# A change to a kernel

A Trainium2 kernel in Tile. Each change is traced through the code before it is run; then its result is given, and at the end why.

## The inputs

From the reference program:

~~~python
D_MODEL = 1024
BATCH = 1
SEQ = 512
DEPTH = 2
DEC_BATCH = 8
DEC_SEQ = 1
PAST_LEN = 2048
PAGE_SIZE = 128
N_A_LAYERS = DEPTH // 2
N_B_LAYERS = DEPTH - N_A_LAYERS
POOL_WINDOWS = (2, 4, 8, 16)
N_POOL_GROUPS = len(POOL_WINDOWS)
POOL_GROUP = D_MODEL // N_POOL_GROUPS
POOL_BUF = max(POOL_WINDOWS) - 1
HEAD_DIM = 64
N_HEADS = D_MODEL // HEAD_DIM
N_KV_HEADS = 4
GROUP = N_HEADS // N_KV_HEADS
KV_DIM = N_KV_HEADS * HEAD_DIM
WINDOW = 128
BLOCK = WINDOW
ROT_DIM = HEAD_DIM // 4
ROPE_THETA = 500000.0
D_FF = 2816
EPS = 1e-5
kernel_name = 'yoco_pool_swa_sink_macaron_step'
_drawn_inputs = setup_inputs
def setup_inputs(seed: int = 0) -> dict:
    key = jax.random.key(seed)
    ks = jax.random.split(key, 20)
    f32 = jnp.float32
    wb = min(WINDOW, PAST_LEN)
    nrm = lambda k, s, sc: jax.random.normal(k, s, f32) * sc
    return {
        'x_prompt': nrm(ks[0], (BATCH, SEQ, D_MODEL), 1.0),
        'x_sample': nrm(ks[1], (DEC_BATCH, DEC_SEQ, D_MODEL), 1.0),
        'state_pool': nrm(ks[2], (N_A_LAYERS, DEC_BATCH, POOL_BUF, D_MODEL), 1.0),
        'cache_k_win': nrm(ks[3], (DEC_BATCH, wb, N_KV_HEADS, HEAD_DIM), 1.0),
        'cache_v_win': nrm(ks[4], (DEC_BATCH, wb, N_KV_HEADS, HEAD_DIM), 1.0),
        'norm_g': 1.0 + nrm(ks[5], (DEPTH, 3, D_MODEL), 0.05),
        'ffn_w_gate': nrm(ks[6], (DEPTH, 2, D_MODEL, D_FF), D_MODEL ** -0.5),
        'ffn_w_up': nrm(ks[7], (DEPTH, 2, D_MODEL, D_FF), D_MODEL ** -0.5),
        'ffn_w_down': nrm(ks[8], (DEPTH, 2, D_FF, D_MODEL), D_FF ** -0.5),
        'pool_w': nrm(ks[9], (N_A_LAYERS, N_POOL_GROUPS, POOL_GROUP, POOL_GROUP), POOL_GROUP ** -0.5),
        'pool_scale': 1.0 + nrm(ks[10], (N_A_LAYERS, D_MODEL), 0.1),
        'kv_norm_g': 1.0 + nrm(ks[11], (D_MODEL,), 0.05),
        'w_kv': nrm(ks[12], (D_MODEL, 2 * KV_DIM), D_MODEL ** -0.5),
        'w_q': nrm(ks[13], (N_B_LAYERS, D_MODEL, N_HEADS * HEAD_DIM), D_MODEL ** -0.5),
        'w_o': nrm(ks[14], (N_B_LAYERS, N_HEADS * HEAD_DIM, D_MODEL), (N_HEADS * HEAD_DIM) ** -0.5),
        'attn_sinks': nrm(ks[15], (N_B_LAYERS, N_HEADS), 0.5),
        'final_norm_g': 1.0 + nrm(ks[16], (D_MODEL,), 0.05),
    }
def setup_inputs(seed=0):
    import zlib
    import numpy as np
    out = dict(_drawn_inputs(seed))
    spreads = {}
    factors = {'attn_sinks': 8.0}
    for name, (base, spread) in spreads.items():
        noise = np.random.default_rng([zlib.crc32(name.encode()), seed]).standard_normal(out[name].shape)
        drawn = base * np.exp(spread * noise) if base else spread * noise
        out[name] = __import__('jax').numpy.asarray(drawn.astype(out[name].dtype))
    for name, factor in factors.items():
        out[name] = (out[name] * factor).astype(out[name].dtype)
    return out
~~~

## The kernel

This version passes the check below. Parts that the changes do not touch are left out, as marked.

~~~python
import math
from contextlib import ExitStack
import numpy as np
import concourse.bass as bass
import concourse.tile as tile
from concourse import mybir
from concourse.masks import make_identity
from concourse._compat import with_exitstack
F32 = mybir.dt.float32
F32R = mybir.dt.float32r
I32 = mybir.dt.int32
AF = mybir.ActivationFunctionType
ALU = mybir.AluOpType
AX = mybir.AxisListType
P = 128
D = 1024
KT = 8
FF = 2816
SP = 512
NS = 8
TOK = SP + NS
TW = TOK + NS
H = TOK // 2
PARTS = (8, 8, 6)
NH = 3
FIRST = 264
NPL = (4, 3, 2, 3)
SEVEN = {(0, 1), (1, 1), (2, 1), (3, 1)}
HD = 64
NB = SP // P
WINS = (2, 4, 8, 16)
EPS = 1e-5
PAST = 2048
NEG = -1.0e30
C_MASK = 0
C_COS = C_MASK + 512
C_SIN = C_COS + TOK
C_SEL = C_SIN + TOK
C_AB = C_SEL + 32
C_CG = C_AB + 2
C_SG = C_CG + TOK
C_END = C_SG + TOK
B_G = 0
B_S = 512
B_T = 520
B_W = 776
PLAN = """
q6 q7 z0 e3 S0 l0 q8 l1 X0 C0 z1 q9 r1 S1 e4 S2 q10 T0 X1 q11 q12 X2 t0 C1 L0 e5 S3 V0 z2 z3 T1
X3 q13 v0 q14 C2 T2 S4 e6 S5 X4 t1 C3 X5 C4 q15 V1 t2 v1 T3 S6 T4 e7 X6 11 r2 t3 C5 C6 S7 V2 t4
V3 v2 v3 10 T5 X7 z4 t5 T6 C7 t6 V4 S8 V5 X8 w0 v4 T7 C8 S9 V6 z5 X9 w1 z6 S10 X10 w2 h0 t7 T8
v5 z7 V7 h1 v6 12 S11 C9 13 t8 v7 X11 C10 w3 T9 V8 h2 20 S12 X12 T10 l2 t9 w4 C11 h3 v8 t10 V9
S13 v9 30 X13 h4 w5 T11 40 V10 v10 S14 C12 41 T12 C13 t11 s1 V11 s3 s2 s0 X14 t12 o0 o1 T13 v11
w6 S15 X15 t13 w7 l3 s4 o2 V12 C14 v12 w8 h5 V13 T14 o3 w9 t14 C15 o4 w10 v13 V14 h6 T15 o5 s6
w11 o6 t15 s5 v14 V15 v15 w12 h7 o7 s7
"""
GATHERS = ((0, 1), (2, 3), (4, 5, 6, 7))
ON_ACT = (2, 1, 1, 0, 1, 2, 2, 1, 0, 2, 0, 2, 0, 0, 1, 0)
ON_POOL = (0, 0, 0, 1, 0, 0, 1, 0, 0, 1, 2, 2, 2, 2, 0, 2)
FILL_T = (0, 0, 0, 0, 0, 0, 2, 1, 0, 0, 1, 0, 0, 0, 0, 0)
FILL_V = (0, 0, 1, 0, 2, 0, 1, 0, 2, 0, 0, 0, 0, 0, 0, 0)
# ... lines 61 to 101 left out
def rows(raw):
    return raw.rearrange("p k c -> p (k c)").rearrange("p (r k c) -> p r k c", r=2, k=KT)
class Weights:
    def __init__(self, nc, rawp, splp, chunks_ahead, ahead):
        self.nc, self.rawp, self.splp = nc, rawp, splp
        self.ca, self.ahead = chunks_ahead, ahead
        self.chunks, self.items = [], []
        self.nl = self.na = self.ns = self.ng = 0
        self.late = None
        self.slow = set()
        self.stop = 10**9
        self.pin = lambda ins: ins
    def chunk(self, *dmas):
        self.chunks.append([list(dmas), None, None])
        return len(self.chunks) - 1
    def piece(self, ch, view):
        self.items.append([ch, view, None])
    def home(self, ch, view, dst):
        self.items.append([ch, view, dst])
    def last(self):
        if self.late is not None:
            self.piece(*self.late)
            self.late = None
    def load(self, i):
        while self.nl <= min(i, len(self.chunks) - 1):
            self.begin(len(self.chunks[self.nl][0]))
            self.nl += 1
    def begin(self, n):
        c = self.chunks[self.nl]
        if c[1] is None:
            c[1] = self.rawp.tile([P, KT, 256], F32, tag="raw", name=f"raw{self.nl}")
        for f in c[0][:n]:
            f(c[1])
        c[0] = c[0][n:]
    def add_up(self, i):
        while self.na <= min(i, len(self.chunks) - 1):
            c = self.chunks[self.na]
            if c[2]:
                c[2](c[1])
            self.na += 1
    def combos(self, ch, again):
        G, V, tmp = self.nc.gpsimd, self.nc.vector, {}
        def blk(raw, r, c):
            return rows(raw)[:, r - 1, 4 * c - 4 : 4 * c, :]
        def loaded(raw):
            s1 = self.splp.tile([P, 4, P], F32, tag="S", name="S", bufs=4)
            tmp[1] = s1
            again(s1)
            G.dma_start(s1, blk(raw, 2, 2), accum_op=ALU.add)
            G.dma_start(blk(raw, 2, 1), blk(raw, 1, 1), accum_op=ALU.add)
        self.chunks[ch][2] = loaded
        def s2(raw):
            V.tensor_tensor(blk(raw, 1, 1), blk(raw, 1, 1), tmp[1], op=ALU.add)
            return blk(raw, 1, 1)
        def s4(raw):
            V.tensor_tensor(blk(raw, 1, 2), blk(raw, 1, 2), blk(raw, 1, 1), op=ALU.add)
            return blk(raw, 1, 2)
# ... lines 159 to 167 left out
    def sums(self, ch, again):
        v = self.combos(ch, again)
        for name in ("A11", "S1"):
            self.piece(ch, v[name])
        self.last()
        for name in ("S2", "A12", "S4", "S3"):
            self.piece(ch, v[name])
        self.late = (ch, v["A22"])
# ... lines 176 to 190 left out
    def _split(self, i):
        nc = self.nc
        while self.ns <= min(i, len(self.items) - 1):
# ... lines 194 to 197 left out
            n = src.shape[1]
            if it[2] is not None:
                dh, dl = it[2]()
                wh = wl = None
            else:
                wh = self.splp.tile([P, 4, P], F32R, tag="wh", name="wh")
                wl = self.splp.tile([P, 4, P], F32R, tag="wl", name="wl")
                dh, dl = wh[:, :n, :], wl[:, :n, :]
            if len(src.shape) == 4:
                dh = dh.rearrange("p k (e d) -> p k e d", e=2)
                dl = dl.rearrange("p k (e d) -> p k e d", e=2)
            pin = self.pin if wh is not None else self.pin_home
            pin(nc.scalar.activation(dh, src, AF.Copy))
            pin(nc.vector.tensor_tensor(dl, src, dh.bitcast(F32), op=ALU.subtract))
            it[2] = (wh, wl)
            held = any(c < it[0] for c, _, _ in self.items[self.ns + 1 : self.ns + 3])
# ... lines 214 to 218 left out
    def get(self):
        self._split(self.ng)
        w = self.items[self.ng][2]
        self.ng += 1
        return w
    def prefetch(self):
        self._split(min(self.ng - 1 + self.ahead, self.stop))
@with_exitstack
def yoco_step(ctx, tc, ins, outs):
# ... lines 228 to 231 left out
    V, S, T = nc.vector, nc.scalar, nc.tensor
    cp = ctx.enter_context(tc.tile_pool(name="cp", bufs=1))
    big = ctx.enter_context(tc.tile_pool(name="big", bufs=8))
    rawp = ctx.enter_context(tc.tile_pool(name="rawp", bufs=3))
    splp = ctx.enter_context(tc.tile_pool(name="splp", bufs=6))
    psp = ctx.enter_context(tc.tile_pool(name="psp", bufs=4, space=bass.MemoryType.PSUM))
    cnt = [0]
    def duo():
        cnt[0] += 1
        return psp.tile([P, 2, 512], F32, tag="ps", name=f"ps{cnt[0]}")
    def ps():
        return duo()[:, 0, :]
    def pair(tags, shape, dtype=F32R):
        return tuple(big.tile(shape, dtype, tag=t, name=t) for t in tags)
    XX, TT, HH = ("xh", "xl"), ("th", "tl"), ("hh", "hl")
    ordered = [False]
    def seq(ins):
        return later(ins) if ordered[0] else ins
    def split(dst, src, scale=None):
        hi, lo = dst
        if scale is None:
            S.activation(hi, src, AF.Copy)
            V.tensor_tensor(lo, src, hi.bitcast(F32), op=ALU.subtract)
        else:
            S.activation(hi, src, AF.Copy, scale=scale)
            V.scalar_tensor_tensor(lo, src, scale, hi.bitcast(F32), op0=ALU.mult, op1=ALU.subtract)
    def later(ins):
        return tc.keep_in_program_order(ins)
    W = Weights(nc, rawp, splp, 2, 5)
    W.pin_home = later
    def ld(dst, src):
        return lambda raw: later(nc.sync.dma_start(dst(raw), src))
    def plain(ch, kt, col):
        n = (kt + 1) // 2
        for k0, k1 in ((0, n), (n, kt)):
            W.piece(ch, lambda raw, k0=k0, k1=k1: raw[:, k0:k1, col : col + P])
            W.last()
    wk = {}
    def last_piece(k, c):
        cols = slice(P, 256) if c == 2 else slice(0, 256)
        o = 0 if c == 2 else P
        def dst():
            if c == 2:
                wk[k] = pair(XX, [P, NH * P])
            return [z[:, o : o + cols.stop - cols.start] for z in wk[k]]
        return (lambda raw: raw[:, k, cols]), dst
    def plan_ffn(l, f):
# ... lines 279 to 281 left out
        t0 = 0
        for pi, n in enumerate(PARTS):
            for j in range(t0, t0 + n):
                c = slice(j * P, (j + 1) * P)
# ... lines 286 to 292 left out
                )
                if j < NPL[2 * l + f]:
                    for k0 in (0, 4):
                        for o in (0, 1):
                            W.piece(ch, lambda raw, k0=k0, o=o: rows(raw)[:, o, k0 : k0 + 4, :])
                else:
                    W.sums(ch, ld(lambda t: t, u3[:, :4, c]))
            if (2 * l + f, pi) in SEVEN:
                tiles = []
                for m in range(0, KT, 2):
# ... lines 303 to 315 left out
            for c in range(4):
                ch = W.chunk(ld(lambda raw, n=n: raw[:, :n, :], d3[:, t0 : t0 + n, c * 256 : (c + 1) * 256]))
                if (l, f) == (1, 1) and t0 + n == sum(PARTS) and c > 1:
                    if c == 2:
                        plain(ch, n, 0)
                    for k in range(n):
                        W.home(ch, *last_piece(k, c))
                    continue
                plain(ch, n, 0)
                plain(ch, n, P)
            t0 += n
    plan_ffn(0, 0)
# ... lines 328 to 369 left out
    ident = cp.tile([P, P], F32, name="ident")
    make_identity(nc, ident)
    ones = cp.tile([P, P], F32, name="ones")
    V.memset(ones, 1.0)
    eps = cp.tile([P, 1], F32, name="eps")
    nc.gpsimd.memset(eps, EPS)
    acc = cp.tile([P, TW], F32, name="acc")
    V.memset(acc[:, TOK:], 0.0)
    x = [cp.tile([P, TOK], F32, name=f"x{k}") for k in range(KT)]
    gT = cp.tile([P, 72], F32, name="gT")
    def gcol(n, k):
        return gT[:, n * 8 + k : n * 8 + k + 1]
    N_KV, N_FIN, N_PS = 6, 7, 8
    r_tok = cp.tile([P, 8], F32, name="r_tok")
    R = cp.tile([P, TOK], F32, name="R")
    def hcols(t, hf):
        return t[:, hf * H : (hf + 1) * H]
    def halves(t):
        return t.rearrange("p (h c) -> p h c", h=2)
    def square(k, pool, tag, order=lambda ins: ins):
        sq = pool.tile([P, TOK], F32, tag=tag, name="sq", bufs=1 if tag == "rp0" else 2)
        order(S.activation(sq, x[k], AF.Square))
        if k == 0:
            order(V.tensor_copy(acc[:, :TOK], sq))
        else:
            order(V.tensor_tensor(acc[:, :TOK], acc[:, :TOK], sq, op=ALU.add))
    pss_ = [None]
    nu = [2]
    def rstd_tok(tiles=(0, P, 2 * P, 3 * P, 400)):
        pss_[0] = duo()
# ... lines 400 to 403 left out
        v, y, t_ = (cp.tile([P, 7], F32, tag=n, name=n)[:, :nt] for n in ("nv", "ny", "nt"))
        later(V.tensor_scalar(v, pss[:, :nt], 1.0 / D, EPS, op0=ALU.mult, op1=ALU.add))
        seq(V.tensor_scalar(y.bitcast(I32), v.bitcast(I32), 1, None, op0=ALU.arith_shift_right))
# ... lines 407 to 412 left out
    def rstd_samples():
        pr2 = pss_[0][:, 0, 8 : 8 + NS]
        seq(T.matmul(pr2, r_tok[:, 4:5].broadcast_to([P, P]), ident[:, 112:120], start=True, stop=True))
        seq(S.copy(R[:, SP:], pr2))
    def rstd_all():
        pr, pr2 = pss_[0][:, 1, :], pss_[0][:, 0, 8 : 8 + NS]
        for t in range(4):
            T.matmul(
                pr[:, t * P : (t + 1) * P], r_tok[:, t : t + 1].broadcast_to([P, P]), ident, start=True, stop=True
            )
        T.matmul(pr2, r_tok[:, 4:5].broadcast_to([P, P]), ident[:, 112:120], start=True, stop=True)
        S.copy(R[:, :SP], pr)
        S.copy(R[:, SP:], pr2)
    def terms(w, xx):
        return ((w[0], xx[0]), (w[0], xx[1]), (w[1], xx[0]))
    def fill(bank, n, pin=seq):
        for _ in range(n):
            pin(T.matmul(bank[:, :P], ones, ones, start=True, stop=True))
    def mm(w, kk, mov, banks, first, last, halves=(0, 1), pin=seq, between=None):
        for i, (a, b) in enumerate(terms(w, mov)):
            for hf in halves:
                ins = T.matmul(
                    banks[:, hf, :H],
                    a[:, kk, :],
                    hcols(b, hf),
                    start=(first and i == 0),
                    stop=(last and i == 2),
                )
                pin(ins)
            if between is not None and i < 2:
                between()
    def mm_tile(mov, banks, prefetch=True):
        nk = len(mov)
        n = (nk + 1) // 2
        for k0, k1 in ((0, n), (n, nk)):
            w = W.get()
            if prefetch:
                W.prefetch()
            for k in range(k0, k1):
                mm(w, k - k0, mov[k], banks, k == 0, k == nk - 1)
    def product(mov, bank, more=False):
        w = W.get()
        W.prefetch()
        for kk in range(4):
            for i, (a, b) in enumerate(terms(w, mov[kk])):
                T.matmul(
                    bank[:, :H],
                    a[:, kk, :],
                    b,
                    start=(not more and kk == 0 and i == 0),
                    stop=(kk == 3 and i == 2),
                    skip_group_check=more,
                )
    def hidden(g, hs):
        hs.take(g)
    class Hidden(list):
        def __init__(self, tags):
            self.tags = tags
        def take(self, g):
            hp = pair(self.tags, [P, TOK])
            split(hp, g)
            self.append(hp)
    class HiddenSums:
        def __init__(self, tmp, mov, tags, n):
            self.tmp, self.mov, self.tags, self.n = tmp, mov, tags, n
            self.b = {q: [] for q in ("B11", "T1", "T2", "B21", "B22", "T3", "T4")}
            self.even = None
        def both(self, z, *names):
            for hf, q in enumerate(names):
                self.b[q].append(tuple(hcols(a, hf) for a in z))
        def more(self, k):
            if k == 0:
                return tuple(splp.tile([P, TOK], F32R, tag="S", name=q, bufs=4) for q in ("ph", "pl"))
            return tuple(self.tmp.tile([P, TOK], F32R, tag=q, name=q, bufs=3) for q in ("ph", "pl"))
        def take(self, g):
            k = len(self.b["T3"])
            if self.even is None:
                b11 = tuple(hcols(z, 1) for z in self.mov[k])
                split(b11, hcols(g, 0))
                self.b["B11"].append(b11)
                t12 = self.tmp.tile([P, TOK], F32, tag="u", name="t12", bufs=nu[0])
                t1 = hcols(t12, 0)
                V.tensor_tensor(t1, hcols(g, 0), hcols(g, 1), op=ALU.subtract)
                z = pair(self.tags, [P, TOK])
                self.both(z, "T1", "T2")
                if 2 * k + 2 == self.n:
                    split(tuple(hcols(a, 0) for a in z), t1)
                self.even = g, t12, z
                return
            (e, t12, z), self.even = self.even, None
            t1, t2 = hcols(t12, 0), hcols(t12, 1)
            t34 = self.tmp.tile([P, TOK], F32, tag="u", name="t34", bufs=nu[0])
            t3, t4 = hcols(t34, 0), hcols(t34, 1)
            V.scalar_tensor_tensor(t2, t1, -1.0, hcols(g, 1), op0=ALU.mult, op1=ALU.subtract)
            if 2 * k + 2 == self.n:
                split(tuple(hcols(a, 1) for a in z), t2)
            else:
                split(z, t12)
            w = pair(self.tags, [P, TOK])
            self.both(w, "B21", "B22")
            split(w, g)
            V.tensor_tensor(t3, hcols(g, 1), hcols(e, 1), op=ALU.subtract)
            V.scalar_tensor_tensor(t4, t2, -1.0, hcols(g, 0), op0=ALU.mult, op1=ALU.subtract)
            v = self.more(k)
            self.both(v, "T3", "T4")
            split(v, t34)
    copied, there = [], [False]
    def known():
        there[0] = True
        while copied:
            copied.pop(0)()
    def plain_tile(tmp, mov, hs, hooks):
        pg, pu = duo(), duo()
        for k0 in (0, 4):
            for banks in (pg, pu):
                w = W.get()
                W.prefetch()
                for k in range(k0, k0 + 4):
                    mm(w, k - k0, mov[k], banks, k == 0, k == KT - 1)
                if hooks:
                    hooks.pop(0)()
        plain_end(tmp, pg, pu, hs)
    def plain_end(tmp, pg, pu, hs):
        g = tmp.tile([P, TOK], F32, tag="g", name="g")
        t = tmp.tile([P, TOK], F32, tag="t", name="t")
        if not there[0]:
            S.copy(halves(g), pg[:, :, :H])
            S.copy(halves(t), pu[:, :, :H])
            def rest():
                V.tensor_tensor(g, g, R, op=ALU.mult)
                S.activation(g, g, AF.Silu)
                V.scalar_tensor_tensor(g, t, -1.0, g, op0=ALU.mult, op1=ALU.mult)
                hidden(g, hs)
            copied.append(rest)
        else:
            V.tensor_tensor(halves(g), pg[:, :, :H], halves(R), op=ALU.mult)
            S.activation(t, g, AF.Silu)
            V.scalar_tensor_tensor(halves(g), pu[:, :, :H], -1.0, halves(t), op0=ALU.mult, op1=ALU.mult)
            hidden(g, hs)
    unfinished = []
    def finish():
        if unfinished:
            unfinished.pop()()
    def strassen_tile(tmp, xx, tt, hs):
        B = lambda src, ks, hf: [tuple(hcols(z, hf) for z in src[k]) for k in ks]
        lo, up = range(4), range(4, 8)
        g = tmp.tile([P, TOK], F32, tag="g", name="g")
        t = tmp.tile([P, TOK], F32, tag="t", name="t")
        sa = tmp.tile([P, TOK], F32, tag="sa", name="sa")
        sb = tmp.tile([P, H], F32, tag="sb", name="sb", bufs=2)
        a, c = duo()[:, 0, :], duo()
        product(B(xx, lo, 0), a)
        S.copy(hcols(sa, 0), a[:, :H])
        product(B(tt, lo, 0), c[:, 1, :])
        S.copy(sb, c[:, 1, :H])
        finish()
        product(B(tt, lo, 1), a, True)
        S.copy(hcols(sa, 1), a[:, :H])
        product(B(xx, up, 0), c[:, 0, :])
        product(B(xx, up, 1), c[:, 1, :], True)
        V.tensor_tensor(halves(g), halves(sa), c[:, :, :H], op=ALU.add)
        V.tensor_tensor(g, g, R, op=ALU.mult)
# ... lines 575 to 577 left out
        def rest():
            V.tensor_tensor(hcols(g, 1), sb, hcols(t, 1), op=ALU.mult)
            product(B(tt, up, 1), a, True)
            V.tensor_tensor(hcols(g, 0), a[:, :H], hcols(t, 0), op=ALU.mult)
            hidden(g, hs)
        unfinished.append(rest)
    def strassen_down(tmp, hs):
        b, st = hs.b, {}
        def head(i):
            a, c = duo()[:, 0, :], duo()
            sa = tmp.tile([P, TOK], F32, tag="sa", name="sa")
            sb = tmp.tile([P, H], F32, tag="sb", name="sb", bufs=2)
            product(b["B11"], a)
            S.copy(hcols(sa, 0), a[:, :H])
            product(b["T1"], c[:, 1, :])
            S.copy(sb, c[:, 1, :H])
            st[i] = a, c, sa, sb
        def second(i):
            a, c, sa, sb = st[i]
            product(b["T2"], a, True)
            S.copy(hcols(sa, 1), a[:, :H])
        def third(i):
            a, c, sa, sb = st[i]
            product(b["B21"], c[:, 0, :])
            product(b["B22"], c[:, 1, :], True)
            u = tmp.tile([P, TOK], F32, tag="u", name="u", bufs=nu[0])
            V.tensor_tensor(halves(u), halves(sa), c[:, :, :H], op=ALU.add)
            V.tensor_tensor(u, u, R, op=ALU.mult)
            V.scalar_tensor_tensor(x[2 * i], u, -0.5, x[2 * i], op0=ALU.mult, op1=ALU.add)
            product(b["T3"], a, True)
            V.tensor_tensor(sb, sb, a[:, :H], op=ALU.add)
        def rest(i):
            a, c, sa, sb = st.pop(i)
            u = tmp.tile([P, TOK], F32, tag="u", name="u", bufs=nu[0])
            V.tensor_tensor(hcols(u, 1), sb, hcols(R, 1), op=ALU.mult)
            product(b["T4"], a, True)
            V.tensor_tensor(hcols(u, 0), a[:, :H], hcols(R, 0), op=ALU.mult)
            V.scalar_tensor_tensor(x[2 * i + 1], u, 0.5, x[2 * i + 1], op0=ALU.mult, op1=ALU.add)
        head(0)
# ... lines 617 to 629 left out
    def sums(tmp, n, tt):
        for k in range(4):
            xa = tmp.tile([P, TOK], F32, tag="sa", name="xa")
            xb = tmp.tile([P, TOK], F32, tag="sa", name="xb")
            for kk, xn in ((k, xa), (k + 4, xb)):
                S.activation(xn, x[kk], AF.Copy, scale=gcol(n, kk))
            t12 = tmp.tile([P, TOK], F32, tag="u", name="t12", bufs=nu[0])
            t34 = tmp.tile([P, TOK], F32, tag="u", name="t34", bufs=nu[0])
            b11, b12, b21, b22 = hcols(xa, 0), hcols(xa, 1), hcols(xb, 0), hcols(xb, 1)
            t1, t2, t3, t4 = hcols(t12, 0), hcols(t12, 1), hcols(t34, 0), hcols(t34, 1)
            later(V.tensor_tensor(t1, b11, b12, op=ALU.subtract))
            V.scalar_tensor_tensor(t2, t1, -1.0, b22, op0=ALU.mult, op1=ALU.subtract)
            tt[k] = pair(TT, [P, TOK])
            split(tt[k], t12)
            yield
            later(V.tensor_tensor(t3, b22, b12, op=ALU.subtract))
            V.scalar_tensor_tensor(t4, t2, -1.0, b21, op0=ALU.mult, op1=ALU.subtract)
            tt[k + 4] = pair(TT, [P, TOK])
            split(tt[k + 4], t34)
            yield
    def ffn(fi, tmp, mov, hooks, tt, tags, after, before_last=None, first=None, by_parts=None, hold=False):
        j = 0
        for pi, n in enumerate(PARTS):
            last = pi == len(PARTS) - 1
            seven = (fi, pi) in SEVEN
            hs = HiddenSums(tmp, mov, tags, n) if seven else Hidden(tags)
            for _ in range(n):
                if j == 0 and first is not None:
                    plain_end(tmp, *first, hs)
                elif j < NPL[fi]:
                    plain_tile(tmp, mov, hs, hooks)
                else:
                    while hooks:
                        hooks.pop(0)()
                    strassen_tile(tmp, mov, tt, hs)
                j += 1
                W.pin = lambda ins: ins
            if seven:
                strassen_down(tmp, hs)
                continue
            nk = (n + 1) // 2
            rest = NH if last and by_parts is not None else 0
            def add(m, bank, hfs):
                c = slice(hfs[0] * H, (hfs[-1] + 1) * H)
                u = tmp.tile([P, TOK], F32, tag="u", name="u", bufs=nu[0])[:, c]
                parts = lambda z: z.rearrange("p (h c) -> p h c", c=H)
                pin = later if last and hold and m == KT - 1 else seq
                pin(V.tensor_tensor(parts(u), bank[:, hfs[0] : hfs[-1] + 1, :H], parts(R[:, c]), op=ALU.mult))
                pin(V.scalar_tensor_tensor(x[m][:, c], u, -0.5, x[m][:, c], op0=ALU.mult, op1=ALU.add))
# ... lines 679 to 682 left out
            for m in (0, 1):
                for k0, k1 in ((0, nk), (nk, n)):
                    w = W.get()
                    for k in range(k0, min(k1, n - 1)):
                        mm(w, k - k0, hs[k], banks[m], k == 0, False)
                    finish()
                late.append((w, m))
            for w, m in late:
                mm(w, n - 1 - nk, hs[n - 1], banks[m], False, True)
            W.prefetch()
            for m in range(KT - rest):
                if m > 1:
                    banks[m] = duo()
                    mm_tile(hs, banks[m])
                add(m, banks[m], (0, 1))
                if last:
                    if hold and m == KT - 1:
                        after(m)
                    if before_last is not None:
                        next(before_last, None)
                    if not hold or m < KT - 1:
                        after(m)
            if rest:
                for _ in range(2 * n):
                    W.get()
                by_parts(hs)
    def ff_pool():
        return tc.tile_pool(name="ff", bufs=2, reuse_waits="tile")
    def deferred(n, tmp, tag, tags, lst, w=TOK, hold=False):
        def f(k):
            z = pair(tags, [P, w])
            if hold and k == KT - 1:
                square(k, tmp, tag, later)
            split(tuple(a[:, :TOK] for a in z), x[k], gcol(n, k))
            lst.append(z)
            if not hold or k < KT - 1:
                square(k, tmp, tag)
        return f
    def start_hooks(tmp, n, tt, late, norm_tok=rstd_tok):
        steps = sums(tmp, n, tt)
        step = lambda: next(steps, None)
        there[0] = False
        none = lambda: None
        def norm():
            norm_tok()
            step()
        def norm_all():
            rstd_all()
            known()
        return [none] * late + [norm, none, norm_all] + [step] * 7
    mov1 = []
    with ff_pool() as tmp:
        xv = x_prompt[0].rearrange("(b p) c -> p b c", p=P)
        xt = {}
        def load_x(eng, c, b2):
            xt[c, b2] = big.tile([P, 2, 256], F32, tag=TT[b2], name="xt")
            later(eng.dma_start(xt[c, b2], xv[:, 2 * b2 : 2 * b2 + 2, c * 256 : (c + 1) * 256]))
        grow = tmp.tile([48, P], F32, tag="g", name="grow")
        grow2 = tmp.tile([24, P], F32, tag="g", name="grow2")
        later(nc.scalar.dma_start(grow, norm_g.rearrange("l n (k p) -> (l n k) p", p=P)))
        xs = [big.tile([NS, 512], F32, tag=t, name="xs") for t in HH]
# ... lines 744 to 748 left out
        warm = cp.tile([P, 1], F32, name="warm")
# ... lines 750 to 757 left out
        W.load(2)
        nc.gpsimd.dma_start(grow2[0:8, :], kv_norm_g.rearrange("(k p) -> k p", p=P))
        nc.gpsimd.dma_start(grow2[8:16, :], final_norm_g.rearrange("(k p) -> k p", p=P))
        nc.gpsimd.dma_start(grow2[16:24, :], pool_scale.rearrange("l (k p) -> (l k) p", p=P))
        sinks = cp.tile([P, 64], F32, name="sinks")
        nsinks = cp.tile([P, 64], F32, name="nsinks")
        sink_s = cp.tile([P, 2], F32, name="sink_s")
        sraw = cp.tile([P, 16], F32, name="sraw")
# ... lines 766 to 771 left out
        def x_tile(k):
# ... lines 773 to 783 left out
            else:
                later(V.tensor_copy(x[k], px))
            later(V.scalar_tensor_tensor(xl, x[k], gcol(0, k), xh.bitcast(F32), op0=ALU.mult, op1=ALU.subtract))
            mov0.append((xh, xl))
        W.pin = later
# ... lines 789 to 793 left out
        for k in range(KT):
            if k == 3:
                ws = [ws[0], ws[1], W.get(), W.get()]
            for o, banks in enumerate(first):
                between = None
                if not (k or o):
                    fill(first[1][:, 0, :], 3, later)
                    between = lambda: fill(first[1][:, 0, :], 1, later)
                mm(ws[k // 4 * 2 + o], k % 4, mov0[k], banks, k == 0, k == KT - 1, pin=later, between=between)
                if not o and k + 2 < KT:
                    x_tile(k + 2)
            if k > 4:
# ... lines 806 to 813 left out
        sel = cp.tile([P, 34], F32, name="sel")
        sts = cp.tile([P, KT, NS], F32, name="sts")
        def pool_prep():
            wp3 = pool_w[0].rearrange("g (k p) c -> p (g k) c", p=P)
            def raw(shape, src):
                r = splp.tile(shape, F32, tag="S", name="pr", bufs=4)
                nc.scalar.dma_start(r, src)
                return r
# ... lines 822 to 837 left out
            for i in range(4):
                prep["w", i] = pair(TT, [P, 2, 256])
                split(prep["w", i], raws[i])
                raws.append(raw([P, 512], bands[:, i, :512]))
                yield
            for i in range(4):
                G = big.tile([P, B_T], F32R, tag="th", name="G")
# ... lines 845 to 848 left out
            for i in range(4):
                S.activation(prep["G", i][:, 512:], raws[8 + i][:, : B_T - 512], AF.Copy)
                bt = big.tile([P, 2, 256], F32R, tag="tl", name="bt")
                split((bt[:, 0, :], bt[:, 1, :]), raws[8 + i][:, B_T - 512 :])
                prep["T", i] = bt
                if i % 2:
                    yield
        after = deferred(1, tmp, "g", XX, mov1, TW, True)
        ffn(0, tmp, mov0, start_hooks(tmp, 0, tt, 2), tt, HH, after, pool_prep(), first, hold=True)
    with tc.tile_pool(name="pm", bufs=2, reuse_waits="tile") as pm:
        for k in range(KT):
            split(tuple(z[:, TOK:TW] for z in mov1[k]), sts[:, k, :])
        tok0 = (0, 128, 256, 384, 400)
        r5 = pm.tile([P, 1], F32, name="r5", bufs=1)
# ... lines 863 to 878 left out
        def zt_evac(views):
            zh = pm.tile([P, 5, 256], F32R, tag="zh", name="zh")
            zl = pm.tile([P, 5, 256], F32R, tag="zl", name="zl")
            for tau in range(5):
                split((zh[:, tau, :], zl[:, tau, :]), views[tau], r_tok[:, tau : tau + 1] if tau < 4 else r5)
            return zh, zl
        def band(gi, zz):
            zh, zl = zz
            Gt, (th, tl) = prep["G", gi], (prep["T", gi][:, 0, :], prep["T", gi][:, 1, :])
            G = lambda c: Gt[:, B_G + c : B_G + c + 256]
            for mi in range(2):
# ... lines 890 to 892 left out
                po, pso = pd[:, 0, :], pd[:, 1, :]
                pl = [(0, zh, th), (0, zl, th), (0, zh, tl), (1, zh, G(0)), (1, zl, G(0))]
                pr = [(1, zh, G(256)), (1, zl, G(256)), (2, zh, G(128)), (2, zl, G(128)), (3, zh, G(0)), (3, zl, G(0))]
                for half, lst in ((0, pl), (1, pr)):
# ... lines 897 to 917 left out
        hx = pm.tile([P, KT, P], F32, name="hx", bufs=1)
# ... lines 919 to 939 left out
        for a in range(2):
# ... lines 941 to 943 left out
            hrow = splp.tile([120, 512], F32, tag="S", name="hrow", bufs=4)
# ... lines 945 to 962 left out
    kvp = ctx.enter_context(tc.tile_pool(name="kvp", bufs=1, space=bass.MemoryType.DRAM))
    kT_kept = [kvp.tile([P, SP], F32, name=f"kT_kept{g}") for g in range(2)]
    v_kept = [kvp.tile([P, 2, 256], F32, name=f"v_kept{b}") for b in range(2)]
    k_new, v_new = (kvp.tile([NS, 256], F32, name=n) for n in ("k_new", "v_new"))
    swap = [i + 8 if i < 8 else i - 8 if i < 16 else i for i in range(32)]
    def rope(out, banks, cosr, sinr, pool, tags):
        n = 1 if tags[0] == "rp0" else 2
        raw = pool.tile([P, TOK], F32, tag=tags[0], name="rp0", bufs=n)
        sw = pool.tile([P, TOK], F32, tag=tags[1], name="rp1", bufs=n)
        S.copy(halves(raw), banks[:, :, :H])
        V.tensor_tensor(out, raw, cosr, op=ALU.mult)
        V.stream_shuffle(sw, raw, swap)
        V.tensor_tensor(sw, sw, sinr, op=ALU.mult)
        V.tensor_tensor(out, out, sw, op=ALU.add)
    mov4 = []
    with ff_pool() as tmp:
# ... lines 979 to 985 left out
        cs = rawp.tile([P, 2, TOK], F32, tag="raw", name="cs")
        nc.scalar.dma_start(cs.rearrange("p a t -> p (a t)"), consts[:, C_COS : C_COS + 2 * TOK])
        def kv_pass(after):
            banks = [duo() for _ in range(2)]
            for k0 in (0, 4):
                ws = [W.get(), W.get()]
                W.prefetch()
                for k in range(k0, k0 + 4):
                    for w, bk in zip(ws, banks):
                        mm(w, k - k0, movk[k], bk, k == 0, k == KT - 1)
                    after(k)
            return banks
        def during_k(k):
            if k == 1:
                rstd_tok()
            if k == 3:
                rstd_all()
        mov3, tt = [], {}
        steps = sums(tmp, 3, tt)
        def during_v(k):
            mov3.append(pair(HH, [P, TOK]))
            split(mov3[k], x[k], gcol(3, k))
            if k >= 4:
                next(steps)
# ... lines 1010 to 1012 left out
        kT = [tmp.tile([P, TOK], F32, tag="ph", name="kT", bufs=3) for g in range(2)]
# ... lines 1014 to 1016 left out
        vT = [tmp.tile([P, TOK], F32, tag="g", name="vT") for g in range(2)]
        for g in range(2):
            V.tensor_tensor(halves(vT[g]), vb[g][:, :, :H], halves(R), op=ALU.mult)
        def outputs():
            win = tmp.tile([P, 256], F32, tag="t", name="win")
# ... lines 1022 to 1026 left out
            knew = tmp.tile([NS, 256], F32, tag="sb", name="knew", bufs=2)
            vnew = tmp.tile([NS, 256], F32, tag="sb", name="vnew", bufs=2)
# ... lines 1029 to 1034 left out
            for b2 in range(2):
# ... lines 1036 to 1040 left out
                vtok = tmp.tile([P, 2, 256], F32, tag="pl", name="vtok", bufs=3)
# ... lines 1042 to 1051 left out
        def attention_prep():
            for i in range(4):
                kc.append(splp.tile([P, 2, 256], F32, tag="S", name="kc", bufs=4))
# ... lines 1055 to 1057 left out
            for i in range(4):
                kept.append(tmp.tile([P, SP], F32, tag="ph" if i < 2 else "pl", name="kept", bufs=3))
# ... lines 1060 to 1082 left out
    with tc.tile_pool(name="at", bufs=2, reuse_waits="tile") as at:
        cst = at.tile([P, 512], F32, name="cst", bufs=1)
        nc.scalar.dma_start(cst, consts[:, C_MASK : C_MASK + 512])
        csq = at.tile([P, 2, TOK], F32, name="csq", bufs=1)
        nc.scalar.dma_start(csq.rearrange("p a t -> p (a t)"), consts[:, C_CG : C_CG + 2 * TOK])
        cosq, sinq = csq[:, 0, :], csq[:, 1, :]
        qz = [at.tile([P, 2, 4, NS], F32, name=f"qz{g}", bufs=1) for g in range(2)]
        for g in range(2):
            nc.gpsimd.memset(qz[g], 0.0)
        nr8 = at.tile([P, NB], F32, name="nr8", bufs=1)
        oS = at.tile([P, KT, NS], F32, name="oS", bufs=1)
        oT, qraw = [], {}
        def q_half(banks, k0):
            w = W.get()
            W.prefetch()
            for k in range(k0, k0 + 4):
                mm(w, k - k0, mov4[k], banks, k == 0, k == KT - 1)
        swap16 = [i + 8 if i % 16 < 8 else i - 8 for i in range(32)]
        turned = {}
        def strips(z):
            return [z[e * 64 : e * 64 + 16, :] for e in range(2)]
        def q_evac(t, banks):
            qraw[t] = big.tile([P, TOK], F32, tag="th", name="qraw")
            later(S.copy(halves(qraw[t]), banks[:, :, :H]))
            s = [t in g for g in GATHERS].index(True)
            t0 = GATHERS[s][0]
            if t == t0:
                turned[s] = at.tile([P, TOK], F32, tag="qT", name="qG", bufs=1)
            for e, rows in enumerate(strips(qraw[t])):
                o = (t - t0) * 32 + e * 16
                later((nc.sync, nc.gpsimd)[e].dma_start(turned[s][o : o + 16, :], rows))
        def q_turn(s):
            r = slice(0, 32 * len(GATHERS[s]))
            G = turned[s][r, :]
            sw = at.tile([P, TOK], F32, tag="rp0", name="rp1", bufs=1)[r, :]
# ... lines 1118 to 1128 left out
        def q_split(t):
            qq[t] = pair(XX, [P, SP])
            split(qq[t], qraw[t][:, :SP])
            for e in range(2):
                rows = slice(e * 64, e * 64 + 64)
                nc.gpsimd.tensor_copy(qz[t // 4][rows, e, t % 4, :], qraw[t][rows, SP:])
        class Unit:
            def __init__(self, t, h):
                self.t, self.h = t, h
                self.bs = (2 * h, 2 * h + 1)
# ... lines 1139 to 1152 left out
            def softmax(self):
                c0 = self.t * 8 + self.h * 4
                nm, self.den = (at.tile([P, 4], F32, tag=n, name=n) for n in ("nm", "den"))
                sm = at.tile([P, 2, TOK], F32, tag="sm", name="sm", bufs=3)
# ... lines 1157 to 1184 left out
            def scale(self):
                den = self.den
                seq(V.reciprocal(den, den))
                for i in range(4):
                    p_ = self.sms[i][:, : 256 if self.bs[i // 2] else P]
                    if i < ON_POOL[2 * self.t + self.h]:
                        seq(nc.gpsimd.tensor_scalar(p_, p_, den[:, i : i + 1], None, op0=ALU.mult))
                    elif i >= 4 - ON_ACT[2 * self.t + self.h]:
                        seq(S.activation(p_, p_, AF.Copy, scale=den[:, i : i + 1]))
                    else:
                        seq(V.tensor_scalar(p_, p_, den[:, i : i + 1], None, op0=ALU.mult))
# ... lines 1196 to 1210 left out
            def turn_split(self):
                both = self.both
                for bi, b in enumerate(self.bs):
                    n = 512 if b else 256
                    pp = pair(XX, [P, 512])
                    split(tuple(z[:, :n] for z in pp), both[:, bi, :n])
                    self.pts.append(pp)
# ... lines 1218 to 1242 left out
            def values_out(self):
                po = self.po
                po3 = po.rearrange("p (b e q) -> p b e q", b=2, e=2)
                if self.h == 0:
                    oT.append(big.tile([P, SP], F32, tag="th", name="oT"))
                for e in range(2):
                    rows = slice(e * 64, e * 64 + 64)
                    dst = oT[self.t][rows, self.bs[0] * P : (self.bs[1] + 1) * P].rearrange("p (b q) -> p b q", b=2)
                    seq(S.copy(dst, po3[rows, :, e, :]))
        qb, qq = {}, {}
        def q_part(t, h):
            if h == 0:
                qb[t] = duo()
            q_half(qb[t], 4 * h)
# ... lines 1257 to 1260 left out
        for t in range(3):
            q_part(t, 0)
            if t == 1:
                seq(V.tensor_scalar(nr8, r_tok[:, :NB], -0.125, None, op0=ALU.mult))
                rstd_samples()
                rs8 = at.tile([P, NS], F32, name="rs8", bufs=1)
# ... lines 1267 to 1273 left out
        prT = at.tile([P, P], F32, name="prT", bufs=1)
        sT = at.tile([P, P], F32, name="sT", bufs=1)
# ... lines 1276 to 1290 left out
        def sample_softmax():
            pd = ps()
            seq(T.transpose(pd[:, :P], sT, ident))
            smx = at.tile([P, 4], F32, name="smx", bufs=1)
            pr = at.tile([P, P], F32, name="pr", bufs=1)
# ... lines 1296 to 1303 left out
        def sample_turn(pr):
            pk = ps()
            seq(T.transpose(pk[:, :P], pr, ident))
            seq(V.tensor_copy(prT, pk[:, :P]))
        def sample_values(b0):
            pk = ps()
            for b in range(b0, b0 + 4):
                for g in range(2):
                    c0 = b * 16 + g * 8
                    o = pk[:, c0 - b0 * 16 : c0 - b0 * 16 + 8]
                    seq(T.matmul(o, vc[0][:, b, g * P : (g + 1) * P], prT[:, c0 : c0 + 8], start=True, stop=True))
            pO5 = pk[:, :64].rearrange("p (b t e i) -> p e t i b", b=4, t=2, e=2)
            for e in range(2):
                rows = slice(e * 64, e * 64 + 64)
                for g in range(2):
                    seq(V.tensor_copy(oS[rows, g * 4 : g * 4 + 4, b0 : b0 + 4], pO5[rows, e, g, :, :]))
        def o_split():
            t = len(mov5)
            z = pair(HH, [P, TOK])
            split(tuple(a[:, :SP] for a in z), oT[t])
            mov5.append(z)
        def o_samples(t):
            split(tuple(a[:, SP:TOK] for a in mov5[t]), oS[:, t, :])
        parts = {}
        def o_part(m, k0, halves_=(0, 1), after=None):
            if m not in parts:
                parts[m] = duo(), W.get()
            bank, w = parts[m]
            W.prefetch()
            for k in range(k0, k0 + 4):
                mm(w, k - k0, mov5[k], bank, k == k0, k == k0 + 3, halves_)
            if halves_[-1] == 1:
                seq(V.tensor_tensor(halves(x[m]), bank[:, :, :H], halves(x[m]), op=ALU.add))
                del parts[m]
                if after is not None:
                    after(m)
        pr_s, vc = [], []
        def load_values():
            vc.append(rawp.tile([P, NS, 256], F32, tag="raw", name="vc"))
            later(nc.sync.dma_start(vc[0], cache_v.rearrange("b s g d -> s b (g d)")))
            nc.gpsimd.dma_start(vc[0][0:1], v_new)
        def w_load(n):
            W.load(o_chunk + n)
        def w_split(n):
            if n == 8:
                W.ca = 2
            W._split(o_piece + n)
# ... lines 1351 to 1382 left out
    with ff_pool() as tmp:
# ... lines 1384 to 1386 left out
        xgs, waiting = {}, []
        A, L = slice(FIRST, FIRST + P), slice(FIRST + P, TOK)
        toks = (slice(0, P), slice(P, 2 * P), A, L)
        E = slice(FIRST - P, FIRST)
        def square_sums(pb, tks):
            for i, tk in enumerate(tks):
                seq(T.matmul(pb[:, 256 + i : 257 + i], acc[:, tk], ones[:, 0:1], start=True, stop=True))
            return pb[:, 256 : 256 + len(tks)]
        def turn(k):
# ... lines 1396 to 1401 left out
            def out(one, other):
                if k % 4 == 0:
                    yt.append(rawp.tile([P, 4, 512], F32, tag="raw", name="yt"))
                    ys.append(big.tile([P, 512], F32, tag=XX[k // 4], name="ys"))
                cols = slice((k % 4) * P, (k % 4 + 1) * P)
                src = pa.rearrange("p (t c) -> p t c", t=4)
                seq(one(yt[k // 4][:, :n, cols], src[:, :n, :]))
                seq(other(ys[k // 4][:, cols], pb[:, :P]))
# ... lines 1410 to 1412 left out
        def scaled(k, c):
            if k not in xgs:
                xgs[k] = tmp.tile([P, TOK], F32, tag=("t", "sa")[k % 2], name="xg")
            seq(S.activation(xgs[k][:, c], x[k][:, c], AF.Copy, scale=gcol(N_FIN, k)))
        def final_after(k):
            square(k, tmp, "g")
            scaled(k, slice(0, TOK))
            if k == 1:
                later(S.activation(warm, ones[:, 0:1], AF.Sqrt))
            waiting.append(k)
            W.ahead += 2
            if len(waiting) > 2:
                k = waiting.pop(0)
                turn(k)(*engines[k % 2])
        rh = tmp.tile([P, 2], F32, name="rh", bufs=1)
        gB = big.tile([P, NH * P], F32, tag="hh", name="gB")
        def norm_tok():
            rstd_tok((0, P, 2 * P, 3 * P, 400, A.start, L.start))
            later(V.tensor_scalar(rh, r_tok[:, 5:7], -0.5, None, op0=ALU.mult))
        nv, ny, nt, rr = (tmp.tile([P, 8], F32, name=n, bufs=1) for n in ("fv", "fy", "ft", "fr"))
        g_fin = final_norm_g.rearrange("(o c) -> o c", o=1)[:, (KT - NH) * P :].broadcast_to([P, NH * P])
        def newton(c, *between):
            v, y, t_ = nv[:, c], ny[:, c], nt[:, c]
            others = iter(between)
            seq(V.reciprocal(y, y))
            next(others, lambda: None)()
            seq(V.tensor_tensor(t_, y, y, op=ALU.mult))
            next(others, lambda: None)()
            seq(V.scalar_tensor_tensor(t_, t_, -0.5, v, op0=ALU.mult, op1=ALU.mult))
            next(others, lambda: None)()
            seq(V.scalar_tensor_tensor(rr[:, c], t_, 1.5, y, op0=ALU.add, op1=ALU.mult))
        def scale(y, r, on_act):
            r = rr[:, r : r + 1]
            if on_act:
                seq(S.activation(y, y, AF.Copy, scale=r))
            else:
                seq(V.tensor_scalar(y, y, r, None, op0=ALU.mult))
        def store(t, a):
            cols = slice(a * 512, (a + 1) * 512)
            n = P if t < 3 else P - NS
            seq(nc.sync.dma_start(y_prompt[0, toks[t].start : toks[t].start + n, cols], yt[a][:n, t, :]))
            if t == 3:
                seq(nc.scalar.dma_start(y_sample[:, 0, cols], yt[a][n:, t, :]))
        def tail(hs):
# ... lines 1457 to 1460 left out
            for i, tk in enumerate((A, L)):
# ... lines 1462 to 1464 left out
                old.append(big.tile([P, NH * P], F32, tag=XX[i], name="old"))
                seq((S.copy, V.tensor_copy)[i](old[i], pd[:, : NH * P]))
            def products(j):
                bank = ps()[:, :FIRST]
                for k in range(n):
                    for i, (a, b) in enumerate(terms(wk[k], hs[k])):
                        a = a[:, j * P : (j + 1) * P]
                        seq(T.matmul(bank, a, b[:, c], start=(k + i == 0), stop=(k == n - 1 and i == 2)))
                return bank
            def turned_round(tk):
                bank = ps()[:, : NH * P]
                for k in range(n):
                    for i, (a, b) in enumerate(terms(wk[k], hs[k])):
                        seq(T.matmul(bank, b[:, tk], a, start=(k + i == 0), stop=(k == n - 1 and i == 2)))
                return bank
            def add(j, bank):
                m = KT - NH + j
                u = tmp.tile([P, TOK], F32, tag="u", name="u", bufs=nu[0])[:, c]
                seq(V.tensor_tensor(u, bank, R[:, c], op=ALU.mult))
                seq(V.scalar_tensor_tensor(x[m][:, c], u, -0.5, x[m][:, c], op0=ALU.mult, op1=ALU.add))
                sq = tmp.tile([P, TOK], F32, tag="g", name="sq")
                seq(S.activation(sq[:, c], x[m][:, c], AF.Square))
                scaled(m, c)
                return lambda: seq(V.tensor_tensor(acc[:, c], acc[:, c], sq[:, c], op=ALU.add))
            def finished(i, bank):
                z = big.tile([P, NH * P], F32, tag="hl", name="z")
                seq(V.scalar_tensor_tensor(z, bank, rh[:, i : i + 1], old[i], op0=ALU.mult, op1=ALU.add))
                sq = tmp.tile([P, TOK], F32, tag="g", name="sq")[:, : NH * P]
                s = nt[:, 6 + i : 7 + i]
                seq(S.activation(sq, z, AF.Square, scale=1.0 / 32, accum_out=s))
                o = slice(3 + i, 4 + i)
                seq(S.activation(ny[:, o], s, AF.Sqrt, bias=nv[:, o]))
                return z, lambda: seq(V.tensor_tensor(nv[:, o], nv[:, o], s, op=ALU.add))
            def scaled_z(i, z):
                seq(
                    V.scalar_tensor_tensor(
                        yt[1][:, 2 + i, P:], z, rr[:, 3 + i : 4 + i], gB, op0=ALU.mult, op1=ALU.mult
                    )
                )
# ... lines 1504 to 1532 left out
            def first(t):
                scale(yt[0][:, t, :], t, False)
                store(t, 0)
                scale(yt[1][:, t, :], t, True)
                store(t, 1)
# ... lines 1538 to 1556 left out
        ffn(3, tmp, mov6, start_hooks(tmp, 5, tt, 1, norm_tok), tt, HH, final_after, by_parts=tail)
_INS = ['x_prompt', 'x_sample', 'state_pool', 'cache_k_win', 'cache_v_win', 'norm_g', 'ffn_w_gate', 'ffn_w_up',
        'ffn_w_down', 'pool_w', 'pool_scale', 'kv_norm_g', 'w_kv', 'w_q', 'w_o', 'attn_sinks', 'final_norm_g']
_OUTS = [((1, 512, 1024), 'float32'), ((8, 1, 1024), 'float32'), ((1, 1, 15, 1024), 'float32'),
         ((1, 8, 15, 1024), 'float32'), ((1, 128, 4, 64), 'float32'), ((1, 128, 4, 64), 'float32'),
         ((8, 128, 4, 64), 'float32'), ((8, 128, 4, 64), 'float32')]
def kernel(**inputs):
# ... lines 1564 to 1571 left out
    for name, a in given.items():
        arrays[f"in_{name}_dram"] = a
        args.append(nc.dram_tensor(f"in_{name}_dram", a.shape, mybir.dt.from_np(a.dtype), kind="ExternalInput").ap())
    outs = []
    for i, (shape, dtype) in enumerate(_OUTS):
        dt = mybir.dt.from_np(np.dtype(dtype))
        outs.append(nc.dram_tensor(f"out_{i}_dram", shape, dt, kind="ExternalOutput").ap())
# ... lines 1579 to 1583 left out
~~~

## The check

Each version is built for the chip and then run in the instruction-level simulator with its race detector on. The run must end, and the outputs must be finite and agree with the reference within bounds. A version can fail by a data race, a semaphore race, a deadlock, NaN or inf, wrong values, a read of memory that it has not written, or a refusal by the build. The simulator fills memory that was never written with NaN and refuses most reads of bytes that still belong to an earlier tile. Tile gives a tile its slot at its first write; tiles of one tag take their slots in the order in which the code first writes them, while other ready work may be reordered; a deadlock over slots is found when the kernel is built.

## Change 1, to the kernel above

~~~diff
--- before.py
+++ after.py
@@ -25,7 +25,7 @@
 NH = 3
 FIRST = 264
 NPL = (4, 3, 2, 3)
-SEVEN = {(0, 1), (1, 1), (2, 1), (3, 1)}
+SEVEN = {(f, p) for f in range(4) for p in (0, 1)}
 HD = 64
 NB = SP // P
 WINS = (2, 4, 8, 16)
@@ -473,8 +473,9 @@
             split(hp, g)
             self.append(hp)
     class HiddenSums:
-        def __init__(self, tmp, mov, tags, n):
+        def __init__(self, tmp, mov, tags, n, plain):
             self.tmp, self.mov, self.tags, self.n = tmp, mov, tags, n
+            self.plain, self.kept = plain, None
             self.b = {q: [] for q in ("B11", "T1", "T2", "B21", "B22", "T3", "T4")}
             self.even = None
         def both(self, z, *names):
@@ -488,8 +489,17 @@
             k = len(self.b["T3"])
             if self.even is None:
                 b11 = tuple(hcols(z, 1) for z in self.mov[k])
+                self.b["B11"].append(b11)
+                if 2 * k < self.plain - 1:
+                    if self.kept is None:
+                        self.kept = tuple(self.tmp.tile([P, TOK], F32R, tag=q, name=q, bufs=3) for q in ("ph", "pl"))
+                    b11 = tuple(hcols(z, k) for z in self.kept)
+                elif self.kept is not None:
+                    for i in range(k):
+                        for z, c in zip(self.mov[i], self.kept):
+                            nc.gpsimd.dma_start(hcols(z, 1), hcols(c, i))
+                    self.kept = None
                 split(b11, hcols(g, 0))
-                self.b["B11"].append(b11)
                 t12 = self.tmp.tile([P, TOK], F32, tag="u", name="t12", bufs=nu[0])
                 t1 = hcols(t12, 0)
                 V.tensor_tensor(t1, hcols(g, 0), hcols(g, 1), op=ALU.subtract)
@@ -652,7 +662,7 @@
         for pi, n in enumerate(PARTS):
             last = pi == len(PARTS) - 1
             seven = (fi, pi) in SEVEN
-            hs = HiddenSums(tmp, mov, tags, n) if seven else Hidden(tags)
+            hs = HiddenSums(tmp, mov, tags, n, NPL[fi] if pi == 0 else 0) if seven else Hidden(tags)
             for _ in range(n):
                 if j == 0 and first is not None:
                     plain_end(tmp, *first, hs)
~~~

### Trace

1. The diff, hunk by hunk.
 - `SEVEN = {(f, p) for f in range(4) for p in (0, 1)}`: part 0 (n = 8) of every ffn now uses `HiddenSums` and `strassen_down`, and `plan_ffn` plans weight sums for it.
 - `__init__(..., n, plain)`: adds `plain` and `kept`.
 - `take`: appends `b11` earlier. For early k it writes B11 into a `kept` pair (tags "ph"/"pl", bufs=3), and later copies it back to `mov[i]` upper halves with `nc.gpsimd.dma_start`.
 - Call site: passes `NPL[fi]` for part 0, else 0.
 - Unprinted but implied: in part 0, `take` now also uses tag "u" (`bufs=nu[0]`), splp tag "S" (bufs=4), and holds a "g" tile from each even j to the odd one.

2. Does B11 overwrite `mov` halves that plain tiles still read? Plain tiles read both halves of `mov[0..7]`. Strassen tiles read `B(xx, lo, 0)`, `B(xx, up, 0)` and `B(xx, up, 1)`, so the upper half of `mov[0..3]` is dead after the last plain tile.
 - f=0, NPL 4: k=0 gives 0 < 3 and k=1 gives 2 < 3, so both go to `kept`. At k=2, 4 < 3 is false, and `range(2)` copies both back.
 - f=1 and f=3, NPL 3: k=0 is kept. k=1 (j=2) gives 2 < 2, false. Tile j=2 is the last plain one and its matmuls are issued before its `take`.
 - f=2, NPL 2: k=0 is kept, and k=1 belongs to a strassen tile.
 `hcols(z, k)` sees k of 0 or 1 only. The guard `2 * k < self.plain - 1` closes this.

3. Is the copy-back legal? It goes SBUF to SBUF, F32R to F32R. The Trainium skill's DMA page says a float32r destination always casts and that a cast needs the GpSimd queue; `nc.gpsimd` is that queue. The copied columns are exactly those `split` wrote (`i` in `range(k)`), so the unwritten second half for f=1..3 is not read. Tile tracks the write after the plain matmuls' reads and the later read by `product(b["B11"], a)`. This closes.

4. "ph"/"pl", 3 slots: `kept` is written first; `more(1)` and `more(2)` take the other two. `more(3)` needs `kept` released, which happens with the copies at k=2 or k=1, earlier in the code. No cycle among these. Whether `kT` (tag "ph") is freed before part 0 of f=2 depends on the partly left out `outputs`; this is not used.

5. HH: two pairs per k, four k, gives 8 of 8 slots, the same count as `Hidden` with n = 8. "S": `more(0)` takes two of four, as part 1 already does beside `combos`. The inside of the SEVEN branch of `plan_ffn` is left out.

6. "u" in ffn 0: who else uses it during part 0? `sums` does, through the hooks. It makes `t12` and `t34` with `bufs=nu[0]`; the printed value is `nu = [2]`.
 In the passing code, part 0 was `Hidden`, whose `take` uses no "u". So `sums` had both slots to itself while plain tiles ran.
 Its `t12` lives across a yield: after the first `yield`, `V.scalar_tensor_tensor(t4, t2, -1.0, b21, ...)` reads `t2 = hcols(t12, 1)`. So a `t12` from `sums` is released only after its own `t34` has a slot.

7. The hooks of ffn 0 by hand: `start_hooks(tmp, 0, tt, 2)` gives none, none, norm, none, norm_all, then seven steps.
 - j=0: `plain_end(tmp, *first, hs)`, no hook; `there[0]` is False, so `rest` is put in `copied`.
 - j=1: none, none; a second `rest` is queued.
 - j=2: norm runs after k0=0. It calls `step()`, so `sums` writes its t12 (call it s12) and yields. Then none; a third `rest` is queued.
 - j=3: after k0=0, norm_all calls `known()`, which runs the three queued rests. The next `step()` comes only after k0=4.

8. First writes of tag "u" in code order:
 - s12, at norm.
 - h12, from rest of j=0: `t12` in `take`, `V.tensor_tensor(t1, ...)`.
 - h34, from rest of j=1: `V.tensor_tensor(t3, hcols(g, 1), hcols(e, 1), ...)`.
 - h12 of k=1, from rest of j=2.
 - s34, from the step after j=3's k0=4.

 With two slots, s12 has one and h12 the other. Can h34 get a slot? h12 is still needed: `V.scalar_tensor_tensor(t4, t2, -1.0, hcols(g, 0), ...)` reads its t2 and writes h34's own t4, so it cannot run before h34 has a slot. s12 is still needed by s34's t4, and s34 is first written after h34. Neither slot can be freed.

9. Can reordering help? Other ready work may move, but tiles of one tag are first written in code order, so s34 cannot go ahead of h34. Even if it could, s34 would face s12 and h12 holding both slots. The cycle is: h34 waits for s12's release, which waits for s34, which waits behind h34. There is no data-dependent path around it.

10. Could `nu[0]` be more than 2 here? It is a mutable list, so some left-out line probably changes it. It is defined as 2 before the first ff pool, and no printed line up to ffn 0 changes it. The passing code needs just two there: s12 and s34 live together, and in part 1's `take` t12 and t34 live together. With three slots the f=0 sequence would go through: h34 would take the third, then h12 and h34 of k=0 would be freed. So the finding rests on the printed value.

11. Does f=3 show the same weakness? Its hooks are none, norm, none, norm_all, steps. At j=2 the `take` leaves h12 of k=1 held until j=3's `rest`. Before strassen j=3, `while hooks` runs the remaining `sums` steps, which need t12 and t34 together: three live "u" tiles again. Strassen j=3 needs `tt` from those very steps. With two slots this is a second cycle; with three it closes.

12. "g", bufs=2, in ffn 0: three `plain_end` calls come before `known()`. The third copy waits for g of j=0, which is now held until the odd `take` in rest of j=1, not just its own split. That take needs g of j=0 and j=1, R and "u", besides the HH and "S" tiles of step 5. R comes from matmuls into `pss_[0]`, allocated before j=3's banks. By itself this is no cycle, but through "u" the g slots also never come free.

13. Weighing. The arithmetic, the B11 detour, the DMA operands and the "ph" slots hold in the printed lines. The fault is tag "u": part 0's `take` now runs between two steps of `sums`, and three tiles must be alive in two slots. It does not depend on timing, and the build's slot allocation meets it before any value is computed. The remaining doubt is an unseen line raising `nu[0]` before ffn 0. The forecast is a deadlock over slots of tag "u" in ffn 0, found when the kernel is built.

Verdict before the run: it deadlocks (chance of passing: 12 in 100).

### Result

The version deadlocked.

~~~text
DeadlockException: Deadlock detected!
Tile xa_704 (needed by I-706, InstActivation from kernel.py::645) is waiting for a slot of tag 'sa' of pool 'ff' (bufs=2); all of that tag's slots are held by xa_526, xb_527.
Tile t34_628 (needed by I-636, InstTensorTensor from kernel.py::524) is waiting for a slot of tag 'u' of pool 'ff' (bufs=2); all of that tag's slots are held by t12_530, t12_621.
Tile g_757 (needed by I-759, InstTensorTensor from kernel.py::558) is waiting for a slot of tag 'g' (without tag= or offset=, a tile's tag is its name) of pool 'ff' (bufs=2); all of that tag's slots are held by g_415, g_573.
Tile ps20_943 (needed by I-949, InstMatmult from kernel.py::458) is waiting for a slot of tag 'ps' of pool 'psp' (bufs=4); all of that tag's slots are held by ps16_577, ps17_578, ps18_768, ps19_769.
Tile wh_962 (needed by I-964, InstActivation from kernel.py::210) is waiting for a slot of tag 'wh' (without tag= or offset=, a tile's tag is its name) of pool 'splp' (bufs=6); all of that tag's slots are held by wh_716, wh_770, wh_811, wh_845, wh_886, wh_945.
If the tiles on a line above must be live at the same time, raise bufs= for their tag or give some of them another tag.
  line 1589, in kernel: with _tile.TileContext(nc, schedule_with_timeline_sim=True) as tc:
~~~

## Trying a fix

Steps 8 and 9 found it: t34_628 (I-636, line 524) waits at 'u', held by t12_530 from sums and t12_621 from take. Step 11 found the variant in ffn 3. Neither user may hold 'u' across hooks; a third slot likely exceeds SBUF.

~~~diff
--- before.py
+++ after.py
@@ -486,4 +486,13 @@
                 return tuple(splp.tile([P, TOK], F32R, tag="S", name=q, bufs=4) for q in ("ph", "pl"))
             return tuple(self.tmp.tile([P, TOK], F32R, tag=q, name=q, bufs=3) for q in ("ph", "pl"))
+        def differences(self, g, k):
+            t12 = self.tmp.tile([P, TOK], F32, tag="u", name="t12", bufs=nu[0])
+            t1 = hcols(t12, 0)
+            V.tensor_tensor(t1, hcols(g, 0), hcols(g, 1), op=ALU.subtract)
+            z = pair(self.tags, [P, TOK])
+            self.both(z, "T1", "T2")
+            if 2 * k + 2 == self.n:
+                split(tuple(hcols(a, 0) for a in z), t1)
+            return t12, z
         def take(self, g):
             k = len(self.b["T3"])
@@ -501,14 +510,8 @@
                     self.kept = None
                 split(b11, hcols(g, 0))
-                t12 = self.tmp.tile([P, TOK], F32, tag="u", name="t12", bufs=nu[0])
-                t1 = hcols(t12, 0)
-                V.tensor_tensor(t1, hcols(g, 0), hcols(g, 1), op=ALU.subtract)
-                z = pair(self.tags, [P, TOK])
-                self.both(z, "T1", "T2")
-                if 2 * k + 2 == self.n:
-                    split(tuple(hcols(a, 0) for a in z), t1)
-                self.even = g, t12, z
+                self.even = g, None if 2 * k < self.plain else self.differences(g, k)
                 return
-            (e, t12, z), self.even = self.even, None
+            (e, made), self.even = self.even, None
+            t12, z = made or self.differences(e, k)
             t1, t2 = hcols(t12, 0), hcols(t12, 1)
             t34 = self.tmp.tile([P, TOK], F32, tag="u", name="t34", bufs=nu[0])
@@ -652,9 +655,9 @@
             tt[k] = pair(TT, [P, TOK])
             split(tt[k], t12)
-            yield
             later(V.tensor_tensor(t3, b22, b12, op=ALU.subtract))
             V.scalar_tensor_tensor(t4, t2, -1.0, b21, op0=ALU.mult, op1=ALU.subtract)
             tt[k + 4] = pair(TT, [P, TOK])
             split(tt[k + 4], t34)
+            yield
             yield
     def ffn(fi, tmp, mov, hooks, tt, tags, after, before_last=None, first=None, by_parts=None, hold=False):
~~~

Each sums body now finishes both 'u' tiles before yielding, and a take of an even plain tile writes none until its odd partner, so two slots serve both. The eight yields and the early T1 of the last pair stay, and no space is added. The sums take the TT slots of `tt[k + 4]` one step sooner. Left-out code of ffn 2, with its 'ph', 'g' and 'S' tiles, could still hide a second deadlock, which weighs most. Chance of passing: 62 in 100.

The patched version passed the check.

The run confirms that the patched version builds and passes; it was not run on a chip. It cures the fault for the check, adds no ordering and keeps the whole change. Given up are the early T1 subtraction of the plain pairs and the spacing of the halves of `sums` over two hooks. The SBUF remark guesses at left-out lines. The change to `sums` and the change to `take` were not tested apart.

## Why change 1 failed

The deciding rule is the check's own: tiles of one tag are first written in code order, and a slot comes free only after its tile's last use. Three tiles of "u" must therefore not be needed together in two slots. In the kernel before the change, part 0 used `Hidden`, which takes no "u" tile, so `sums` could hold one across its yield.

On a chip. The build stops while the instructions are being ordered, so no program exists and nothing reaches a chip.

The trace in hindsight. The forecast was right; step 8 with step 6 decided it. Step 7, "norm runs after k0=0" at j=2, is false: `if hooks` stands inside `for banks`, four hooks a tile. So norm falls in j=1, `norm_all` is j=2's first hook, and two rests are queued, not three. Step 8's h12 "from rest of j=2" before s34 is therefore false, and its s34 comes from j=2's second hook, not from j=3. Step 12, "three `plain_end` calls come before `known()`", should be two. Step 11's "`while hooks` runs the remaining `sums` steps" is false: ffn 3 has eleven hooks, so its three plain tiles use them all. There s34 comes in j=1 while j=0's t12 is held. That second cycle was not run and rests on an unseen `nu[0]`; in the patched version neither `sums` nor the `take` of an even plain tile holds "u" there. Step 10's doubt is settled by bufs=2.

To carry over. When a change makes one routine allocate from a tag that an interleaved generator also uses across its yields, list the tag's first writes in code order with the hooks counted by the loop's indentation. Wherever all the slots are held, check that one of the held tiles can be released without a tile that has still to get a slot of that tag.
